# A change to a kernel

A Trainium2 kernel in raw Bass. Each change is traced through the code before it is run; then its result is given, and at the end why.

## The inputs

From the reference program:

~~~python
D_MODEL = 1024
BATCH = 1
SEQ = 256
DEPTH = 1
GRID_W = 64
CTX_LEN = 256
N_MIXERS = 2
MIXER_GDN = 0
MIXER_POOL = 1
N_DIRS = 2
GDN_HEADS = 8
GDN_HEAD_DIM = 128
GDN_KEY_DIM = GDN_HEADS * GDN_HEAD_DIM
GDN_VALUE_DIM = GDN_HEADS * GDN_HEAD_DIM
GDN_QKV_DIM = 2 * GDN_KEY_DIM + GDN_VALUE_DIM
GDN_AB_DIM = N_DIRS * 2 * GDN_HEADS
GDN_PROJ_DIM = GDN_QKV_DIM + GDN_VALUE_DIM + GDN_AB_DIM
CONV_W = 5
CHUNK = 64
POOL_WINDOWS = (2, 4, 8, 16)
POOL_GROUPS = len(POOL_WINDOWS)
POOL_GROUP_DIM = D_MODEL // POOL_GROUPS
N_EXPERTS = 16
EC_CAPACITY_FACTOR = 2
D_EXPERT = 2048
N_MOD = 6
RMS_EPS = 1e-6
DEPTH_2 = 2
Q_BLOCK = 128
D_RNN = 1024
N_RNN_BLOCKS = 8
RNN_BLOCK = D_RNN // N_RNN_BLOCKS
CONV_WIDTH = 4
LRU_C = 8.0
N_HEADS = 16
HEAD_DIM = 64
D_ATTN = N_HEADS * HEAD_DIM
D_FF = 2816
EPS = 1e-6
N_BRANCH = 2
OFF_LRU_X = 0
OFF_LRU_G = OFF_LRU_X + D_RNN
OFF_Q = OFF_LRU_G + D_RNN
OFF_K = OFF_Q + D_ATTN
OFF_V = OFF_K + D_ATTN
OFF_F = OFF_V + D_ATTN
def setup_inputs(seed=0):
    out = dict(first_inputs(seed))
    for name, value in second_inputs(seed + 1).items():
        if name != "x":
            out[name + "_2"] = value
    return out
def setup_inputs(seed=0):
    import zlib
    import numpy as np
    out = dict(_drawn_inputs(seed))
    spreads = {}
    factors = {'ctx': 4.091,
     'c_ctx': 8.0,
     'b_mod': 2.801,
     'norm_mix_g': 8.0,
     'norm_ffn_g': 8.0,
     'gdn_o_gain': 8.0,
     'g_ffn1_2': 4.462,
     'g_mix_2': 4.825,
     'b_gate_2': 8.0,
     'conv_b_2': 2.822,
     'b_a_2': 26.841,
     'b_x_2': 8.0,
     'g_q_2': 8.0,
     'g_k_2': 8.0,
     'g_ffn2_2': 5.088}
    for name, (base, spread) in spreads.items():
        noise = np.random.default_rng([zlib.crc32(name.encode()), seed]).standard_normal(out[name].shape)
        drawn = base * np.exp(spread * noise) if base else spread * noise
        out[name] = __import__('jax').numpy.asarray(drawn.astype(out[name].dtype))
    for name, factor in factors.items():
        out[name] = (out[name] * factor).astype(out[name].dtype)
    return out
~~~

## The kernel

This version passes the check below. Parts that the changes do not touch are left out, as marked.

~~~python
from contextlib import ExitStack
import concourse.bass as bass
from concourse import mybir
ALU = mybir.AluOpType
ACT = mybir.ActivationFunctionType
F32 = mybir.dt.float32
AX_X = mybir.AxisListType.X
P = 128
D = 1024
KC = D // P
T = 256
NT = T // P
# ... lines 13 to 26 left out
AH = 16
HD = 64
# ... lines 29 to 35 left out
C_CAUSAL = 7
# ... lines 37 to 46 left out
        self.sem = {n: ctx.enter_context(nc.semaphore(f"{stage}_{n}")) for n in per_turn}
        self.made = {n: 0 for n in per_turn}
    def next(self, name):
        self.made[name] += 1
        return self.sem[name]
    def value(self, turn, name, count):
        return turn * self.per[name] + count
# ... lines 54 to 65 left out
        def sb(name, shape):
            return ctx.enter_context(nc.sbuf_tensor(name, shape, F32))
        const = env.const
        ident = const[:, C_ID, :]
        ones = const[:, C_ONES, :]
        ring = env.ring
        ps = env.ps
# ... lines 73 to 79 left out
        uT = sb("uT", [P, KC, 2 * T])
# ... lines 81 to 87 left out
        gates = sb("gates", [P, 4, 16])
# ... lines 89 to 117 left out
        S = sb("state", [P, 2, P])
# ... lines 119 to 121 left out
        oT = sb("oT", [P, HEADS, T])
# ... lines 123 to 214 left out
            pe.wait_ge(pre.sem["xn"], 4)
# ... lines 216 to 229 left out
            pe.wait_ge(pre.sem["gates"], 1)
# ... lines 231 to 314 left out
                            pe.wait_ge(hs.sem["S"], hs.value(h, "S", 2 * (c - 1) + d + 1))
# ... lines 316 to 403 left out
                act.wait_ge(hs.sem["v_ps"], hs.value(h, "v_ps", 1))
# ... lines 405 to 426 left out
                act.wait_ge(hs.sem["o_ps"], hs.value(h, "o_ps", 1))
# ... lines 428 to 447 left out
                nc.vector.tensor_scalar(xrow[:, t, :], xrow[:, t, :], stat[:, 0, t:t + 1], None, ALU.mult).then_inc(pre.next("xn"), 1)
# ... lines 449 to 473 left out
            nc.vector.scalar_tensor_tensor(gates[:], gt1[:, 2], -1.0, alog[:].unsqueeze(1).to_broadcast((P, 4, 16)), ALU.mult, ALU.mult).then_inc(pre.next("gates"), 1)
# ... lines 475 to 489 left out
                def link(ins):
                    ins.then_inc(hs.next("dself"), 1)
                    dve.wait_ge(hs.sem["dself"], hs.value(h, "dself", hs.made["dself"]))
# ... lines 493 to 570 left out
                            nc.vector.tensor_copy(S[:, d, :], ps[2 + d][:, 0:P]).then_inc(hs.next("S"), 1)
                        else:
                            nc.vector.scalar_tensor_tensor(S[:, d, :], S[:, d, :], hsc[:, 4, u:u + 1], ps[2 + d][:, 0:P], ALU.mult, ALU.add).then_inc(hs.next("S"), 1)
# ... lines 574 to 604 left out
def first_block_moe(nc, env):
    a = env.inputs
    with ExitStack() as ctx:
        def sb(name, shape):
            return ctx.enter_context(nc.sbuf_tensor(name, shape, F32))
        const, ring, ps, hT, modT, vec = env.const, env.ring, env.ps, env.hT, env.modT, env.vec
        ident = const[:, C_ID, :]
        ones = const[:, C_ONES, :]
        S = EXPERTS * CAP
        G = 4
        GC = D // G
        uT = sb("moe_uT", [P, KC, T])
# ... lines 617 to 621 left out
        mx = sb("aff_stats", [P, 3, NT])
# ... lines 623 to 631 left out
        hid = sb("hidden", [P, 512])
# ... lines 633 to 732 left out
        def _(act):
# ... lines 734 to 738 left out
            for t in range(NT):
                nc.scalar.activation(aff[:, t, :], ps[1][:, t * EXPERTS:(t + 1) * EXPERTS], ACT.Exp, bias=mx[:, 0, t:t + 1],
                                              accum_out=mx[:, 1, t:t + 1]).then_inc(pre.next("m_exp"), 1)
# ... lines 742 to 757 left out
        def _(dve):
            def link(ins):
                ins.then_inc(pre.next("m_self"), 1)
                dve.wait_ge(pre.sem["m_self"], pre.made["m_self"])
# ... lines 762 to 776 left out
            for e in range(EXPERTS):
                if e % 2 == 0:
                    dve.wait_ge(pre.sem["rank_rows_ps"], e // 2 + 1)
                row = ps[(e // 2) % 8][:, (e % 2) * T:(e % 2 + 1) * T]
# ... lines 781 to 832 left out
def layer_plan():
# ... lines 834 to 836 left out
    for name, out, parts in (("w_down1_2", down1, (3, 3, 3, 3, 3, 3, 2, 2)), ("w_down2_2", down2, (4, 3, 3, 3, 3, 3, 3))):
        k = 0
        for n in parts:
# ... lines 840 to 850 stand in the diff
    assert len(plan) % NR == 0
    return plan
# ... lines 853 to 855 left out
V_FFN, V_MIX, V_BG, V_CW, V_CB, V_BA, V_BX, V_LAM, V_GQ, V_GK, V_BF, NVL = (0, 96), 8, 16, 32, 64, 72, 80, 88, 104, 105, 106, 107
# ... lines 857 to 867 left out
def second_block(nc, env, out):
    a = env.inputs
    with ExitStack() as ctx:
        def sb(name, shape):
            return ctx.enter_context(nc.sbuf_tensor(name, shape, F32))
        const, ring, ps, hT = env.const, env.ring, env.ps, env.hT
        ident = const[:, C_ID, :]
# ... lines 875 to 877 left out
        vl = sb("layer_vecs", [P, NVL])
        lam = sb("lru_softplus", [P, 5, KC])
# ... lines 880 to 886 stand in the diff
        xr = sb("lru_x", [P, KC, T])
        sqn = xr
        r = sb("lru_r", [P, KC, T])
# ... lines 890 to 914 stand in the diff
        def full_at(layer, i):
            return layer * (16 * LAYER_SLABS // NR) + 16 * (EXPERTS * EXPERT_SLABS // NR + (i % NR < EARLY_MOD) + i // NR + 1)
# ... lines 917 to 953 left out
        def _(pe):
# ... lines 955 to 958 left out
            with pe.Fori(0, LAYERS) as l:
                pe.wait_ge(ly.sem["layer_done"], ly.value(l, "layer_done", 1))
                slab = [0]
                def take():
                    i = slab[0]
                    pe.wait_ge(env.full[i % NR], full_at(l, i))
                    return ring[:, i % NR, :]
                def used(ins):
                    ins.then_inc(env.slab_free, 1)
                    slab[0] += 1
# ... lines 969 to 971 left out
                            pe.wait_ge(ly.sem["nsq"], ly.value(l, "nsq", 4 * n + k // 2 + 1))
                        i = nc.tensor.matmul(ps[0][:, 0:T], ones, sqn[:, k, :], start=(k == 0), stop=(k == KC - 1))
                    i.then_inc(ly.next("nsum_ps"), 1)
                    pe.wait_ge(ly.sem["xn"], ly.value(l, "xn", 8 * n + 8))
                def columns(x, bank_of, name, before):
                    w = take()
                    for b in range(2):
                        before(b)
                        bank = ps[bank_of(b)]
                        for j in (2 * b, 2 * b + 1):
                            for k in range(KC):
                                i = nc.tensor.matmul(bank[:, (j % 2) * T:(j % 2 + 1) * T], w[:, k * 512 + j * P:k * 512 + (j + 1) * P], x[:, k, :],
                                                     start=(j % 2 == 0 and k == 0), stop=(k == KC - 1), skip_group_check=True)
                        if b == 0:
                            i.then_inc(ly.next(name), 1)
                    return i
                def ffn(n):
                    banks = 2 * FC // 2
                    for s in range(banks // 2):
                        def before(b, s=s):
                            at = 2 * s + b - 4
                            if at >= 0:
                                if at < FC // 2:
                                    pe.wait_ge(ly.sem["gate_act"], ly.value(l, "gate_act", 11 * n + at + 1))
                                else:
                                    pe.wait_ge(ly.sem["hid"], ly.value(l, "hid", 11 * n + at - 11 + 1))
# ... lines 998 to 1002 left out
                        pe.wait_ge(ly.sem["hid"], ly.value(l, "hid", 11 * n + (k0 + nk - 1) // 2 + 1))
# ... lines 1004 to 1017 left out
                for s in range(4):
                    w = take()
                    for b in (2 * s, 2 * s + 1):
                        if b >= 4:
                            pe.wait_ge(ly.sem["qk_norm"], ly.value(l, "qk_norm", b - 3))
                        for j in range(2):
                            jj = 2 * (b % 2) + j
                            for k in range(KC):
                                i = nc.tensor.matmul(ps[b % 4][:, j * T:(j + 1) * T], w[:, k * 512 + jj * P:k * 512 + (jj + 1) * P], uT[:, k, :],
                                                     start=(j == 0 and k == 0), stop=(k == KC - 1), skip_group_check=True)
                        if b % 2 == 0:
                            i.then_inc(ly.next("qk_ps"), 1)
                        else:
# ... lines 1031 to 1036 stand in the diff
                        if s == 0 and t == 1:
                            qk_sums(7)
                        pe.wait_ge(ly.sem["qk_norm"], ly.value(l, "qk_norm", 5 + 2 * s + t))
                        for k in range(KC):
                            i = nc.tensor.matmul(ps[2 * s + t][:, :], uT[:, k, t * P:(t + 1) * P], w[:, k * 512:(k + 1) * 512], start=(k == 0), stop=(k == KC - 1))
# ... lines 1042 to 1122 stand in the diff
                    used(columns(xr, lambda b, s=s: 2 * s + b, "wo_ps", lambda b: None))
                norm(2)
                ffn(1)
                assert slab[0] == LAYER_SLABS
            pe.wait_ge(ly.sem["layer_done"], ly.value(LAYERS, "layer_done", 1))
            for t in range(NT):
                for k in range(KC):
                    i = nc.tensor.transpose(ps[2 * t + k // 4][:, (k % 4) * P:(k % 4 + 1) * P], hT[:, k, t * P:(t + 1) * P], ident)
                    if k % 4 == 3:
# ... lines 1132 to 1138 stand in the diff
            return env.slab_free, l * LAYER_SLABS + SLABS_BEFORE + first_slab + b // 2 + 1
        def through(l, i):
            return l * LAYER_SLABS + SLABS_BEFORE + i + 1
        def two(ap):
            return ap.rearrange("p (k t) -> p k t", k=2)
        @block.scalar
        def _(act):
            with act.Fori(0, LAYERS) as l:
                act.wait_ge(ly.sem["layer_done"], ly.value(l, "layer_done", 1))
                act.wait_ge(ly.sem["vl"], ly.value(l, "vl", 1))
# ... lines 1149 to 1153 left out
                    act.wait_ge(ly.sem["nsum_ps"], ly.value(l, "nsum_ps", n + 1))
# ... lines 1155 to 1159 left out
                act.wait_ge(ly.sem["l_self"], ly.value(l, "l_self", 3))
# ... lines 1161 to 1164 left out
                for b in range(8):
                    act.wait_ge(*bank_of_run(l, "qk_ps", b, S_QK))
# ... lines 1167 to 1169 left out
                    if b >= 1:
                        if b >= 2:
                            act.wait_ge(ly.sem["qk_norm"], ly.value(l, "qk_norm", b - 1))
                        nc.scalar.activation(rnb[:], ps[4 + (b - 1) % 2][:, :], ACT.Sqrt, bias=env.eps[:, 0:1], scale=1.0 / HD).then_inc(ly.next("qk_root"), 1)
# ... lines 1174 to 1232 stand in the diff
        def _(dve):
            dve.wait_ge(pre.sem["lvecs_ps"], 1)
            nc.vector.tensor_copy(vall[:], ps[0][:, 0:LAYERS * P].rearrange("p (l n) -> p l n", l=LAYERS)[:, :, 0:NVL]).then_inc(pre.next("lvecs"), 1)
            dve.wait_ge(pre.sem["lvecs"], 1)
            nc.vector.memset(mx[:, 0, 0, 0:1], 0.0).then_inc(ly.sem["layer_done"], 1)
            with dve.Fori(0, LAYERS) as l:
                dve.wait_ge(ly.sem["layer_done"], ly.value(l, "layer_done", 1))
                def link(ins):
                    ins.then_inc(ly.next("l_self"), 1)
                    dve.wait_ge(ly.sem["l_self"], ly.value(l, "l_self", ly.made["l_self"]))
                nc.vector.tensor_copy(vl[:], vall[:, bass.ds(l, 1), :].rearrange("p o n -> p (o n)")).then_inc(ly.next("vl"), 1)
                dve.wait_ge(ly.sem["vl"], ly.value(l, "vl", 1))
# ... lines 1245 to 1260 left out
                nc.vector.tensor_scalar(lam[:, 4, :], lam[:, 2, :], LRU_C / 2, None, ALU.mult).then_inc(ly.next("lam"), 1)
                def norm(n):
                    c0 = (V_FFN[0], V_MIX, V_FFN[1])[n]
                    dve.wait_ge(ly.sem["nroot"], ly.value(l, "nroot", n + 1))
                    link(nc.vector.reciprocal(rnb[:, 0:T], rnb[:, 0:T]))
                    for k in range(KC):
                        nc.vector.scalar_tensor_tensor(uT[:, k, :], hT[:, k, :], vl[:, c0 + k:c0 + k + 1], rnb[:, 0:T], ALU.mult, ALU.mult).then_inc(ly.next("xn"), 1)
                def ffn(n):
# ... lines 1269 to 1273 left out
                        nc.vector.tensor_tensor(hid[:, c:c + 2, :], two(ps[b % 4][:, :]), hid[:, c:c + 2, :], ALU.mult).then_inc(ly.next("hid"), 1)
                    dve.wait_ge(env.slab_free, through(l, S_DOWN_END[n]))
                    for c in range(4):
                        ins = nc.vector.scalar_tensor_tensor(hT[:, 2 * c:2 * c + 2, :], two(ps[4 + c][:, :]), 0.5, hT[:, 2 * c:2 * c + 2, :], ALU.mult, ALU.add)
# ... lines 1278 to 1283 left out
                for b in range(8):
                    dve.wait_ge(ly.sem["qk_root"], ly.value(l, "qk_root", b + 1))
                    link(nc.vector.reciprocal(rnb[:], rnb[:]))
# ... lines 1287 to 1318 stand in the diff
                    link(nc.vector.tensor_tensor(ig[:, sl, :], ig[:, sl, :], r[:, sl, :], ALU.mult))
                    for n in (2 * c, 2 * c + 1):
# ... lines 1321 to 1344 stand in the diff
                for b in range(4):
                    dve.wait_ge(*bank_of_run(l, "ya_ps", b, S_AO))
                    link(nc.vector.tensor_tensor(gates[:, 8 + 2 * b:10 + 2 * b, :], gates[:, 8 + 2 * b:10 + 2 * b, :], two(ps[4 + b][:, :]), ALU.mult))
                    nc.vector.tensor_tensor(xr[:, 2 * b:2 * b + 2, :], gates[:, 2 * b:2 * b + 2, :], gates[:, 8 + 2 * b:10 + 2 * b, :], ALU.add).then_inc(ly.next("m"), 1)
                for b in range(4):
                    dve.wait_ge(*bank_of_run(l, "wo_ps", b, S_WO))
                    nc.vector.tensor_tensor(hT[:, 2 * b:2 * b + 2, :], two(ps[b][:, :]), hT[:, 2 * b:2 * b + 2, :], ALU.add).then_inc(ly.next("res"), 1)
                norm(2)
                ffn(1).then_inc(ly.next("layer_done"), 1)
# ... lines 1354 to 1359 left out
def build(nc, inputs, out, stages="abc", dbg=None):
    env = Env()
    env.inputs = inputs
    with ExitStack() as ctx:
        env.ctx = ctx
        def sb(name, shape):
            return ctx.enter_context(nc.sbuf_tensor(name, shape, F32))
        env.const = sb("const_masks", [P, N_SHARED, P])
        env.ring = sb("slab_ring", [P, NR, SLAB])
        env.hT = sb("hT", [P, KC, T])
        env.modT = sb("modT", [P, 2, 48])
        env.vec = sb("vec_cols", [P, 216])
        env.eps = sb("eps_col", [P, 1])
        env.ps = [ctx.enter_context(nc.psum_tensor(f"bank{i}", [P, 512], F32)) for i in range(8)]
        env.full = [ctx.enter_context(nc.semaphore(f"slot_full{i}")) for i in range(NR)]
        env.slab_free = env.ctx.enter_context(nc.semaphore("slab_free"))
        env.stage_done = env.ctx.enter_context(nc.semaphore("stage_done"))
# ... lines 1377 to 1379 left out
        env.load = load
# ... lines 1381 to 1384 left out
        env.layer_prefetch = (lambda sp: layer_prefetch(nc, env, sp)) if "c" in stages else (lambda sp: None)
# ... lines 1386 to 1430 left out
def kernel(**inputs):
# ... lines 1432 to 1437 left out
    for name in _INS:
        arrays[f"in_{name}"] = _np.ascontiguousarray(inputs[name])
        aps[name] = nc.dram_tensor(f"in_{name}", arrays[f"in_{name}"].shape, _mybir.dt.float32, kind="ExternalInput").ap()
    arrays["in_masks"] = constants()
    aps["const"] = nc.dram_tensor("in_masks", arrays["in_masks"].shape, _mybir.dt.float32, kind="ExternalInput").ap()
# ... lines 1443 to 1446 left out
~~~

## The check

Each version is built for the chip and then run in the instruction-level simulator with its race detector on. The run must end, and the outputs must be finite and agree with the reference within bounds. A version can fail by a data race, a semaphore race, a deadlock, NaN or inf, wrong values, a read of memory that it has not written, or a refusal by the build. The simulator fills memory that was never written with NaN and refuses most reads of bytes that still belong to an earlier tile.

## Change 1, to the kernel above

~~~diff
--- before.py
+++ after.py
@@ -840,11 +840,13 @@
             out.append((name, "rows", k, n))
             k += n
         assert k == FC
-    w = [("w_in_2", "cols", 2 * D + n * 512, 512) for n in range(6)]
+    w = [("w_in_2", "cols", 2 * D + n * 512, 512) for n in range(4)]
     w += [("w_in_2", "cols", 5 * D, AH)]
+    w += [("w_in_2", "cols", 4 * D + n * 512, 512) for n in range(2)]
     w += [("w_in_2", "cols", n * 512, 512) for n in range(2)]
+    w += [("w_in_2", "cols", D, 512)]
     w += [("w_a_2", "blocks", 0, 8), ("w_x_2", "blocks", 0, 8)]
-    w += [("w_in_2", "cols", D + n * 512, 512) for n in range(2)]
+    w += [("w_in_2", "cols", D + 512, 512)]
     w += [("w_in_2", "cols", 5 * D + AH + n * 512, 512) for n in range(4)]
     w += [(name, "cols", n * 512, 512) for name in ("w_lru_out_2", "w_attn_out_2", "w_o_2") for n in range(2)]
     plan = up1 + down1 + w + up2 + down2
@@ -880,7 +882,7 @@
         uT = sb("layer_uT", [P, KC, T])
         hid = sb("ffn_hidden", [P, FC, T])
         gates = hid[:, 0:16, :]
-        Sx = hid[:, 16:22, :].rearrange("p a b -> p (a b)").rearrange("p (h c) -> p h c", h=4)
+        Sx = hid[:, 16:22, :].rearrange("p a b -> p (a b)").rearrange("p (b h c) -> p b h c", b=2, h=2)
         qn = sb("qnT", [P, KC, T])
         kn = sb("knT", [P, KC, T])
         vtok = sb("v_tokens", [P, NT, D])
@@ -890,25 +892,25 @@
         ig = sb("lru_i", [P, KC, T])
         la = xr
         gl = sb("lru_gelu", [P, KC, T])
-        oT = uT
+        oT = qn
         sqb = sb("qk_squares", [P, 512])
         rnb = sb("rnorms", [P, 512])
         pT = sb("probsT", [P, 384])
         fg = sb("forget", [AH, 3, T])
         cumt = sb("cum_tokens", [P, NT, AH])
-        mx = sb("attn_stats", [P, 3, NT, 4])
+        mx = sb("attn_stats", [P, 2, 3, NT, 2])
         xrow = r[:].rearrange("p k t -> p (k t)")
         s_rows = ctx.enter_context(nc.semaphore("layer_rows_loaded"))
         s_out = ctx.enter_context(nc.semaphore("out_stored"))
         pre = Signals(nc, ctx, "out", {"rows_zero": 0, "lvecs_ps": 0, "lvecs": 0, "outT_ps": 0, "out_rows": 0})
         ly = Signals(nc, ctx, "layer", {
-            "layer_done": 1, "vl": 1, "l_self": 69, "nsq": 12, "nsum_ps": 3, "nroot": 3, "xn": 24,
+            "layer_done": 1, "vl": 1, "l_self": 77, "nsq": 12, "nsum_ps": 3, "nroot": 3, "xn": 24,
             "up_ps": 22, "gate_act": 22, "hid": 22, "res": 8,
             "qk_ps": 4, "qk_sq": 8, "qk_sum_ps": 8, "qk_root": 8, "qk_norm": 8, "v_ps": 2, "v_out": 4,
             "f_in": 1, "f_act": 3, "cum": 1, "cumT_ps": 1, "cumt": 1,
             "lx_ps": 2, "xr0": 4, "xr": 4, "ra_ps": 3, "r": 4, "ix_ps": 3, "i": 4, "lg_ps": 2, "lgelu": 4, "g_ps": 4, "gate": 8,
             "lam_y": 1, "lam": 1, "ix": 4, "lexp": 1, "ltanh": 1, "lsqrt": 1, "lru": 4,
-            "s_ps": 16, "s_masked": 4, "s_max": 4, "s_exp": 4, "p_norm": 4, "pT_ps": 16, "pT": 16, "o_ps": 4, "o_out": 4,
+            "s_ps": 8, "s_masked": 8, "s_max": 8, "s_exp": 8, "p_norm": 8, "pT_ps": 16, "pT": 16, "o_ps": 8, "o_out": 8,
             "yl_ps": 2, "ml": 4, "ya_ps": 2, "m": 4, "wo_ps": 2})
         stage = ctx.enter_context(ExitStack())
         block = stage.enter_context(nc.Block())
@@ -1031,6 +1033,10 @@
                             used(i)
                         if b >= 1:
                             qk_sums(b - 1)
+                w = take()
+                for k in range(KC):
+                    i = nc.tensor.matmul(ps[6][0:AH, 0:T], w[:, k * AH:(k + 1) * AH], uT[:, k, :], start=(k == 0), stop=(k == KC - 1))
+                used(i)
                 for s in range(2):
                     w = take()
                     for t in range(NT):
@@ -1042,81 +1048,100 @@
                         if t == 0:
                             i.then_inc(ly.next("v_ps"), 1)
                     used(i)
-                w = take()
+                def scores(p):
+                    if p:
+                        pe.wait_ge(ly.sem["s_masked"], ly.value(l, "s_masked", p))
+                    for lo, hi, q0 in ((0, P, 0), (P, 384, P)):
+                        for hh in range(2):
+                            r0 = hh * HD
+                            nc.tensor.matmul(ps[4 + hh][:, lo:hi], qn[r0:r0 + HD, p, q0:q0 + P], kn[r0:r0 + HD, p, 0:hi - lo],
+                                             start=(lo == 0), stop=False, skip_group_check=True)
+                    for lo, hi in ((0, P), (P, 384)):
+                        for hh in range(2):
+                            row = ident[0:AH, 2 * p + hh:2 * p + hh + 1].to_broadcast((AH, P))
+                            i = nc.tensor.matmul(ps[4 + hh][:, lo:hi], row, fg[:, 2, 0:hi - lo], start=False, stop=True, skip_group_check=True)
+                    i.then_inc(ly.next("s_ps"), 1)
+                def probs_transposed(p, hh):
+                    if hh == 0:
+                        pe.wait_ge(ly.sem["p_norm"], ly.value(l, "p_norm", p + 1))
+                    pe.wait_ge(ly.sem["pT"], ly.value(l, "pT", 2 * p + hh)) if p + hh else pe.wait_ge(ly.sem["cumt"], ly.value(l, "cumt", 1))
+                    for n in range(3):
+                        i = nc.tensor.transpose(ps[6][:, n * P:(n + 1) * P], Sx[:, p % 2, hh, n * P:(n + 1) * P], ident)
+                    i.then_inc(ly.next("pT_ps"), 1)
+                def head_out(p, hh):
+                    pe.wait_ge(ly.sem["pT"], ly.value(l, "pT", 2 * p + hh + 1))
+                    if hh == 0 and p >= 2:
+                        pe.wait_ge(ly.sem["o_out"], ly.value(l, "o_out", p - 1))
+                    h, r0 = 2 * p + hh, hh * HD
+                    ob = ps[7][r0:r0 + HD, (p % 2) * T:(p % 2 + 1) * T]
+                    nc.tensor.matmul(ob, vtok[:, 0, h * HD:(h + 1) * HD], pT[:, 0:T], start=True, stop=False, skip_group_check=True)
+                    i = nc.tensor.matmul(ob[:, P:], vtok[:, 1, h * HD:(h + 1) * HD], pT[:, T:384], start=False, stop=True, skip_group_check=True)
+                    if hh == 1:
+                        i.then_inc(ly.next("o_ps"), 1)
+                def with_pair(step, x, name, banks, before):
+                    w = take()
+                    if step < 8:
+                        scores(step)
+                    for j in range(4):
+                        if j % 2 == 0:
+                            before(j // 2)
+                        if step and j == 1:
+                            probs_transposed(step - 1, 0)
+                        elif step and j == 2:
+                            head_out(step - 1, 0)
+                            probs_transposed(step - 1, 1)
+                        elif step and j == 3:
+                            head_out(step - 1, 1)
+                        for k in range(KC):
+                            i = nc.tensor.matmul(ps[banks[j // 2]][:, (j % 2) * T:(j % 2 + 1) * T], w[:, k * 512 + j * P:k * 512 + (j + 1) * P], x[:, k, :],
+                                                 start=(j % 2 == 0 and k == 0), stop=(k == KC - 1), skip_group_check=True)
+                        if j == 1:
+                            i.then_inc(ly.next(name), 1)
+                    used(i)
+                def wait_v(s):
+                    return lambda b: pe.wait_ge(ly.sem["v_out"], ly.value(l, "v_out", 2 * s + b + 1))
+                def wait_n(name, n):
+                    return lambda b: pe.wait_ge(ly.sem[name], ly.value(l, name, n + b + 1))
+                pe.wait_ge(ly.sem["cum"], ly.value(l, "cum", 1))
                 pe.wait_ge(ly.sem["qk_norm"], ly.value(l, "qk_norm", 8))
-                for k in range(KC):
-                    i = nc.tensor.matmul(ps[4][0:AH, 0:T], w[:, k * AH:(k + 1) * AH], uT[:, k, :], start=(k == 0), stop=(k == KC - 1))
-                used(i)
-                def lx_before(b, s=0):
-                    pe.wait_ge(ly.sem["f_in"], ly.value(l, "f_in", 1)) if s == 1 else None
-                used(columns(uT, lambda b: 6 + b, "lx_ps", lambda b: None))
-                used(columns(uT, lambda b: 4 + b, "lx_ps", lambda b: lx_before(b, 1)))
+                for t in range(NT):
+                    i = nc.tensor.matmul(ps[6][:, t * AH:(t + 1) * AH], fg[:, 1, t * P:(t + 1) * P], ident[0:AH, 0:AH], start=(t == 0), stop=True,
+                                         skip_group_check=True)
+                i.then_inc(ly.next("cumT_ps"), 1)
+                with_pair(0, uT, "lx_ps", (0, 1), wait_v(0))
+                with_pair(1, uT, "lx_ps", (2, 3), wait_v(1))
+                with_pair(2, uT, "lg_ps", (0, 1), wait_n("xr", 0))
                 for which in range(2):
                     w = take()
                     for n in range(8):
+                        b = n // 2
                         if n % 2 == 0:
                             if which == 0:
-                                pe.wait_ge(ly.sem["xr"], ly.value(l, "xr", (n // 2) + 1))
-                                pe.wait_ge(ly.sem["v_out"], ly.value(l, "v_out", n // 2 + 1))
+                                pe.wait_ge(ly.sem["xr"], ly.value(l, "xr", 4))
+                                if b >= 2:
+                                    pe.wait_ge(ly.sem["lgelu"], ly.value(l, "lgelu", b - 1))
                             else:
-                                pe.wait_ge(ly.sem["xr"], ly.value(l, "xr", 4))
-                        i = nc.tensor.matmul(ps[4 * which + n // 2][:, (n % 2) * T:(n % 2 + 1) * T], w[:, n * P:(n + 1) * P], xr[:, n, :],
+                                pe.wait_ge(ly.sem["r"], ly.value(l, "r", b + 1))
+                        i = nc.tensor.matmul(ps[(2 + b) % 4][:, (n % 2) * T:(n % 2 + 1) * T], w[:, n * P:(n + 1) * P], xr[:, n, :],
                                              start=(n % 2 == 0), stop=True, skip_group_check=True)
                         if n % 2 == 1 and n < 7:
                             i.then_inc(ly.next(("ra_ps", "ix_ps")[which]), 1)
                     used(i)
-                for s in range(2):
-                    used(columns(uT, lambda b, s=s: 2 * s + b, "lg_ps", lambda b, s=s: pe.wait_ge(ly.sem["r"], ly.value(l, "r", 2 * s + b + 1))))
-                for s in range(4):
-                    used(columns(uT, lambda b, s=s: (4 + 2 * s + b) % 8, "g_ps",
-                                 lambda b, s=s: pe.wait_ge(ly.sem["i"], ly.value(l, "i", 2 * s + b + 1)) if s < 2 else pe.wait_ge(ly.sem["lgelu"], ly.value(l, "lgelu", 2 * (s - 2) + b + 1))))
-                pe.wait_ge(ly.sem["cum"], ly.value(l, "cum", 1))
-                pe.wait_ge(ly.sem["gate"], ly.value(l, "gate", 8))
-                for t in range(NT):
-                    i = nc.tensor.matmul(ps[7][:, t * AH:(t + 1) * AH], fg[:, 1, t * P:(t + 1) * P], ident[0:AH, 0:AH], start=(t == 0), stop=True,
-                                         skip_group_check=True)
-                i.then_inc(ly.next("cumT_ps"), 1)
-                for g in range(4):
-                    if g >= 1:
-                        pe.wait_ge(ly.sem["s_masked"], ly.value(l, "s_masked", g))
-                    for hh in range(4):
-                        h = 4 * g + hh
-                        r0, tile = (h % 2) * HD, h // 2
-                        row = ident[0:AH, h:h + 1].to_broadcast((AH, P))
-                        for lo, hi, q0 in ((0, P, 0), (P, 384, P)):
-                            nc.tensor.matmul(ps[hh][:, lo:hi], qn[r0:r0 + HD, tile, q0:q0 + P], kn[r0:r0 + HD, tile, 0:hi - lo],
-                                             start=(lo == 0), stop=False, skip_group_check=True)
-                            i = nc.tensor.matmul(ps[hh][:, lo:hi], row, fg[:, 2, 0:hi - lo], start=False, stop=True, skip_group_check=True)
-                        i.then_inc(ly.next("s_ps"), 1)
-                    pe.wait_ge(ly.sem["p_norm"], ly.value(l, "p_norm", g + 1))
-                    if g == 0:
-                        pe.wait_ge(ly.sem["cumt"], ly.value(l, "cumt", 1))
-                    for hh in range(4):
-                        h = 4 * g + hh
-                        r0 = (h % 2) * HD
-                        n = 4 * g + hh
-                        if n >= 2:
-                            pe.wait_ge(ly.sem["pT"], ly.value(l, "pT", n - 1))
-                        bank = ps[4 + n % 2]
-                        nc.tensor.transpose(bank[:, 0:P], Sx[:, hh, 0:P], ident)
-                        nc.tensor.transpose(bank[:, P:2 * P], Sx[:, hh, P:2 * P], ident)
-                        nc.tensor.transpose(bank[:, 2 * P:3 * P], Sx[:, hh, 2 * P:3 * P], ident).then_inc(ly.next("pT_ps"), 1)
-                        pe.wait_ge(ly.sem["pT"], ly.value(l, "pT", n + 1))
-                        if hh == 0 and g >= 2:
-                            pe.wait_ge(ly.sem["o_out"], ly.value(l, "o_out", g - 1))
-                        ob = ps[6 + g % 2][r0:r0 + HD, (hh // 2) * T:(hh // 2 + 1) * T]
-                        nc.tensor.matmul(ob, vtok[:, 0, h * HD:(h + 1) * HD], pT[:, 0:T], start=(hh < 2), stop=False, skip_group_check=True)
-                        i = nc.tensor.matmul(ob[:, P:], vtok[:, 1, h * HD:(h + 1) * HD], pT[:, T:384], start=False, stop=True, skip_group_check=True)
-                    i.then_inc(ly.next("o_ps"), 1)
-                for s in range(2):
-                    if s == 0:
-                        pe.wait_ge(ly.sem["s_masked"], ly.value(l, "s_masked", 4))
+                with_pair(3, uT, "lg_ps", (2, 3), wait_n("i", 0))
+                with_pair(4, uT, "g_ps", (0, 1), wait_n("i", 2))
+                with_pair(5, uT, "g_ps", (2, 3), wait_n("lgelu", 2))
+                with_pair(6, uT, "g_ps", (0, 1), wait_n("gate", 0))
+                with_pair(7, uT, "g_ps", (2, 3), wait_n("gate", 2))
+                def lo_before(b):
+                    if b == 0:
                         pe.wait_ge(ly.sem["lru"], ly.value(l, "lru", 4))
-                    used(columns(gl, lambda b, s=s: 2 * s + b, "yl_ps", lambda b: None))
+                    pe.wait_ge(ly.sem["gate"], ly.value(l, "gate", 5 + b))
+                with_pair(8, gl, "yl_ps", (0, 1), lo_before)
+                used(columns(gl, lambda b: 2 + b, "yl_ps", lambda b: pe.wait_ge(ly.sem["gate"], ly.value(l, "gate", 7 + b))))
                 for s in range(2):
                     if s == 0:
                         pe.wait_ge(ly.sem["pT"], ly.value(l, "pT", 16))
-                        pe.wait_ge(ly.sem["o_out"], ly.value(l, "o_out", 4))
+                        pe.wait_ge(ly.sem["o_out"], ly.value(l, "o_out", 8))
                     used(columns(oT, lambda b, s=s: 4 + 2 * s + b, "ya_ps", lambda b: None))
                 pe.wait_ge(ly.sem["m"], ly.value(l, "m", 4))
                 for s in range(2):
@@ -1132,7 +1157,7 @@
                         i.then_inc(pre.next("outT_ps"), 1)
         S_UP = (0, 11 + 8 + 17 + 6)
         S_DOWN_END = (11 + 8 - 1, LAYER_SLABS - 1)
-        S_QK, S_V, S_F, S_LX, S_WA, S_WX, S_LG, S_G, S_LO, S_AO, S_WO = 19, 23, 25, 26, 28, 29, 30, 32, 36, 38, 40
+        S_QK, S_F, S_V, S_LX, S_LG0, S_WA, S_WX, S_LG1, S_G, S_LO, S_AO, S_WO = 19, 23, 24, 26, 28, 29, 30, 31, 32, 36, 38, 40
         def bank_of_run(l, name, b, first_slab, before=0):
             if b % 2 == 0:
                 return ly.sem[name], ly.value(l, name, before + b // 2 + 1)
@@ -1174,59 +1199,104 @@
                 act.wait_ge(ly.sem["qk_sum_ps"], ly.value(l, "qk_sum_ps", 8))
                 act.wait_ge(ly.sem["qk_norm"], ly.value(l, "qk_norm", 7))
                 nc.scalar.activation(rnb[:], ps[5][:, :], ACT.Sqrt, bias=env.eps[:, 0:1], scale=1.0 / HD).then_inc(ly.next("qk_root"), 1)
-                for b in range(4):
-                    act.wait_ge(*bank_of_run(l, "v_ps", b, S_V))
-                    nc.scalar.activation(vtok[:, b % 2, (b // 2) * 512:(b // 2 + 1) * 512], ps[b][:, :], ACT.Copy).then_inc(ly.next("v_out"), 1)
                 act.wait_ge(ly.sem["f_in"], ly.value(l, "f_in", 1))
                 for n, (f, s, b) in enumerate(((ACT.Abs, 1.0, 0.0), (ACT.Exp, -1.0, 0.0), (ACT.Ln, 1.0, 1.0))):
                     src = fg[:, 0, :] if n == 0 else fg[:, 1, :]
                     nc.scalar.activation(fg[:, 1, :], src, f, scale=s, bias=b).then_inc(ly.next("f_act"), 1)
                     act.wait_ge(ly.sem["f_act"], ly.value(l, "f_act", n + 1))
                 for b in range(4):
+                    act.wait_ge(*bank_of_run(l, "v_ps", b, S_V))
+                    nc.scalar.activation(vtok[:, b % 2, (b // 2) * 512:(b // 2 + 1) * 512], ps[b][:, :], ACT.Copy).then_inc(ly.next("v_out"), 1)
+                def exps(p):
+                    act.wait_ge(ly.sem["s_max"], ly.value(l, "s_max", p + 1))
+                    for hh in range(2):
+                        for t, (lo, hi) in enumerate(((0, P), (P, 384))):
+                            i = nc.scalar.activation(Sx[:, p % 2, hh, lo:hi], Sx[:, p % 2, hh, lo:hi], ACT.Exp, bias=mx[:, p % 2, 1, t, hh:hh + 1], accum_out=mx[:, p % 2, 2, t, hh:hh + 1])
+                    i.then_inc(ly.next("s_exp"), 1)
+                def probs_out(p, hh):
+                    act.wait_ge(ly.sem["pT_ps"], ly.value(l, "pT_ps", 2 * p + hh + 1))
+                    nc.scalar.activation(pT[:], ps[6][:, 0:384], ACT.Copy).then_inc(ly.next("pT"), 1)
+                def heads_out(p):
+                    act.wait_ge(ly.sem["o_ps"], ly.value(l, "o_ps", p + 1))
+                    nc.scalar.activation(oT[:, p, :], ps[7][:, (p % 2) * T:(p % 2 + 1) * T], ACT.Copy).then_inc(ly.next("o_out"), 1)
+                def lx_out(b):
                     act.wait_ge(*bank_of_run(l, "lx_ps", b, S_LX))
                     for j in range(2):
                         n = 2 * b + j
-                        i = nc.scalar.activation(xr[:, n, :], ps[(6, 7, 4, 5)[b]][:, j * T:(j + 1) * T], ACT.Identity,
+                        i = nc.scalar.activation(xr[:, n, :], ps[b][:, j * T:(j + 1) * T], ACT.Identity,
                                                  scale=vl[:, V_CW + 24 + n:V_CW + 25 + n], bias=vl[:, V_CB + n:V_CB + n + 1])
                     i.then_inc(ly.next("xr0"), 1)
-                for which, (dst, bias, name, dn, s) in enumerate(((r, V_BA, "ra_ps", "r", S_WA), (ig, V_BX, "ix_ps", "i", S_WX))):
+                def lg_out(b):
+                    act.wait_ge(ly.sem["lg_ps"], ly.value(l, "lg_ps", b // 2 + 1)) if b % 2 == 0 else act.wait_ge(env.slab_free, through(l, (S_LG0, S_LG1)[b // 2]))
+                    nc.scalar.activation(gl[:, 2 * b:2 * b + 2, :], two(ps[b][:, :]), ACT.Gelu_apprx_tanh).then_inc(ly.next("lgelu"), 1)
+                def rx_out(which):
+                    dst, bias, name, dn, s = ((r, V_BA, "ra_ps", "r", S_WA), (ig, V_BX, "ix_ps", "i", S_WX))[which]
                     for b in range(4):
                         act.wait_ge(ly.sem[name], ly.value(l, name, b + 1)) if b < 3 else act.wait_ge(env.slab_free, through(l, s))
                         for j in range(2):
                             n = 2 * b + j
-                            i = nc.scalar.activation(dst[:, n, :], ps[4 * which + b][:, j * T:(j + 1) * T], ACT.Sigmoid, bias=vl[:, bias + n:bias + n + 1])
+                            i = nc.scalar.activation(dst[:, n, :], ps[(2 + b) % 4][:, j * T:(j + 1) * T], ACT.Sigmoid, bias=vl[:, bias + n:bias + n + 1])
                         i.then_inc(ly.next(dn), 1)
-                for b in range(4):
-                    act.wait_ge(*bank_of_run(l, "lg_ps", b, S_LG))
-                    nc.scalar.activation(gl[:, 2 * b:2 * b + 2, :], two(ps[b][:, :]), ACT.Gelu_apprx_tanh).then_inc(ly.next("lgelu"), 1)
-                for b in range(8):
+                def gate_out(b):
                     act.wait_ge(*bank_of_run(l, "g_ps", b, S_G))
                     for j in range(2):
                         n = 2 * b + j
-                        i = nc.scalar.activation(gates[:, n, :], ps[(4 + b) % 8][:, j * T:(j + 1) * T], ACT.Sigmoid, bias=vl[:, V_BG + n:V_BG + n + 1])
+                        i = nc.scalar.activation(gates[:, n, :], ps[b % 4][:, j * T:(j + 1) * T], ACT.Sigmoid, bias=vl[:, V_BG + n:V_BG + n + 1])
                     i.then_inc(ly.next("gate"), 1)
-                act.wait_ge(ly.sem["lam"], ly.value(l, "lam", 1))
-                act.wait_ge(ly.sem["r"], ly.value(l, "r", 4))
-                act.wait_ge(ly.sem["ix"], ly.value(l, "ix", 4))
-                for n in range(KC):
-                    i = nc.scalar.activation(la[:, n, :], r[:, n, :], ACT.Exp, scale=lam[:, 3, n:n + 1])
-                i.then_inc(ly.next("lexp"), 1)
-                for n in range(KC):
-                    i = nc.scalar.activation(r[:, n, :], r[:, n, :], ACT.Tanh, scale=lam[:, 4, n:n + 1])
-                i.then_inc(ly.next("ltanh"), 1)
-                act.wait_ge(ly.sem["ltanh"], ly.value(l, "ltanh", 1))
-                nc.scalar.activation(r[:], r[:], ACT.Sqrt).then_inc(ly.next("lsqrt"), 1)
-                for g in range(4):
-                    act.wait_ge(ly.sem["s_max"], ly.value(l, "s_max", g + 1))
-                    for hh in range(4):
-                        for t, (lo, hi) in enumerate(((0, P), (P, 384))):
-                            i = nc.scalar.activation(Sx[:, hh, lo:hi], Sx[:, hh, lo:hi], ACT.Exp, bias=mx[:, 1, t, hh:hh + 1], accum_out=mx[:, 2, t, hh:hh + 1])
-                    i.then_inc(ly.next("s_exp"), 1)
-                    for hh in range(4):
-                        act.wait_ge(ly.sem["pT_ps"], ly.value(l, "pT_ps", 4 * g + hh + 1))
-                        nc.scalar.activation(pT[:], ps[4 + hh % 2][:, 0:384], ACT.Copy).then_inc(ly.next("pT"), 1)
-                    act.wait_ge(ly.sem["o_ps"], ly.value(l, "o_ps", g + 1))
-                    nc.scalar.activation(oT[:, 2 * g:2 * g + 2, :], two(ps[6 + g % 2][:, :]), ACT.Copy).then_inc(ly.next("o_out"), 1)
+                def decay_rates():
+                    act.wait_ge(ly.sem["lam"], ly.value(l, "lam", 1))
+                    act.wait_ge(ly.sem["r"], ly.value(l, "r", 4))
+                    act.wait_ge(ly.sem["ix"], ly.value(l, "ix", 4))
+                    for n in range(KC):
+                        i = nc.scalar.activation(la[:, n, :], r[:, n, :], ACT.Exp, scale=lam[:, 3, n:n + 1])
+                    i.then_inc(ly.next("lexp"), 1)
+                def decay_tanh():
+                    for n in range(KC):
+                        i = nc.scalar.activation(r[:, n, :], r[:, n, :], ACT.Tanh, scale=lam[:, 4, n:n + 1])
+                    i.then_inc(ly.next("ltanh"), 1)
+                def decay_root():
+                    act.wait_ge(ly.sem["ltanh"], ly.value(l, "ltanh", 1))
+                    nc.scalar.activation(r[:], r[:], ACT.Sqrt).then_inc(ly.next("lsqrt"), 1)
+                exps(0)
+                lx_out(0)
+                lx_out(1)
+                exps(1)
+                probs_out(0, 0)
+                lx_out(2)
+                probs_out(0, 1)
+                heads_out(0)
+                lx_out(3)
+                exps(2)
+                probs_out(1, 0)
+                lg_out(0)
+                probs_out(1, 1)
+                heads_out(1)
+                lg_out(1)
+                rx_out(0)
+                rx_out(1)
+                exps(3)
+                decay_rates()
+                probs_out(2, 0)
+                lg_out(2)
+                probs_out(2, 1)
+                heads_out(2)
+                lg_out(3)
+                for step in range(4, 8):
+                    if step > 4:
+                        gate_out(2 * (step - 4) - 1)
+                    if step == 5:
+                        decay_root()
+                    exps(step)
+                    if step == 4:
+                        decay_tanh()
+                    probs_out(step - 1, 0)
+                    gate_out(2 * (step - 4))
+                    probs_out(step - 1, 1)
+                    heads_out(step - 1)
+                gate_out(7)
+                probs_out(7, 0)
+                probs_out(7, 1)
+                heads_out(7)
                 norm(2)
                 ffn(1)
         @block.vector
@@ -1287,32 +1357,45 @@
                     dst, g = (qn, V_GQ) if b < 4 else (kn, V_GK)
                     nc.vector.scalar_tensor_tensor(dst[:, 2 * (b % 4):2 * (b % 4) + 2, :], two(ps[b % 4][:, :]), vl[:, g:g + 1], two(rnb[:]), ALU.mult, ALU.mult).then_inc(ly.next("qk_norm"), 1)
                 dve.wait_ge(env.slab_free, through(l, S_F))
-                nc.vector.tensor_scalar(fg[:, 0, :], ps[4][0:AH, 0:T], vl[0:AH, V_BF:V_BF + 1], None, ALU.add).then_inc(ly.next("f_in"), 1)
+                nc.vector.tensor_scalar(fg[:, 0, :], ps[6][0:AH, 0:T], vl[0:AH, V_BF:V_BF + 1], None, ALU.add).then_inc(ly.next("f_in"), 1)
                 dve.wait_ge(ly.sem["f_act"], ly.value(l, "f_act", 3))
                 link(nc.vector.scalar_tensor_tensor(fg[:, 0, :], fg[:, 0, :], 0.0, fg[:, 1, :], ALU.min, ALU.subtract))
                 link(nc.vector.tensor_tensor_scan(fg[:, 1, :], const[0:AH, C_ONES2:C_ONES2 + 2, :].rearrange("p a b -> p (a b)"), fg[:, 0, :], 0.0, ALU.mult, ALU.add))
                 nc.vector.tensor_scalar(fg[:, 2, :], fg[:, 1, :], -1.0, None, ALU.mult).then_inc(ly.next("cum"), 1)
-                for b in range(4):
+                def taps(b):
                     dve.wait_ge(ly.sem["xr0"], ly.value(l, "xr0", b + 1))
                     for j in range(3):
                         o = 3 - j
                         for m in range(2):
                             n = 2 * b + m
-                            i = nc.vector.scalar_tensor_tensor(xr[:, n, o:T], ps[(6, 7, 4, 5)[b]][:, m * T:(m + 1) * T - o], vl[:, V_CW + 8 * j + n:V_CW + 8 * j + n + 1], xr[:, n, o:T], ALU.mult, ALU.add)
+                            i = nc.vector.scalar_tensor_tensor(xr[:, n, o:T], ps[b][:, m * T:(m + 1) * T - o], vl[:, V_CW + 8 * j + n:V_CW + 8 * j + n + 1], xr[:, n, o:T], ALU.mult, ALU.add)
                         if j < 2:
                             link(i)
                         else:
                             i.then_inc(ly.next("xr"), 1)
-                for c in range(4):
-                    dve.wait_ge(ly.sem["i"], ly.value(l, "i", c + 1))
-                    if c == 3:
-                        dve.wait_ge(env.slab_free, through(l, S_WX))
-                    nc.vector.tensor_tensor(ig[:, 2 * c:2 * c + 2, :], ig[:, 2 * c:2 * c + 2, :], xr[:, 2 * c:2 * c + 2, :], ALU.mult).then_inc(ly.next("ix"), 1)
-                dve.wait_ge(ly.sem["cumT_ps"], ly.value(l, "cumT_ps", 1))
-                nc.vector.tensor_copy(cumt[:], ps[7][:, 0:NT * AH].rearrange("p (t h) -> p t h", t=NT)).then_inc(ly.next("cumt"), 1)
-                dve.wait_ge(ly.sem["cumt"], ly.value(l, "cumt", 1))
+                def masked(p):
+                    dve.wait_ge(ly.sem["s_ps"], ly.value(l, "s_ps", p + 1))
+                    if p >= 2:
+                        dve.wait_ge(ly.sem["pT_ps"], ly.value(l, "pT_ps", 2 * (p - 1)))
+                    sx, m = Sx[:, p % 2], mx[:, p % 2]
+                    for hh in range(2):
+                        h = 2 * p + hh
+                        nc.vector.scalar_tensor_tensor(sx[:, hh, 0:P], ps[4 + hh][:, 0:P], cumt[:, 0, h:h + 1], const[:, C_CAUSAL + 1, :], ALU.add, ALU.add)
+                        i = nc.vector.scalar_tensor_tensor(sx[:, hh, P:384], ps[4 + hh][:, P:384], cumt[:, 1, h:h + 1], const[:, C_CAUSAL:C_CAUSAL + 2, :].rearrange("p a b -> p (a b)"), ALU.add, ALU.add)
+                    i.then_inc(ly.next("s_masked"), 1)
+                    dve.wait_ge(ly.sem["s_masked"], ly.value(l, "s_masked", p + 1))
+                    nc.vector.reduce_max(m[:, 0, 0, :], sx[:, :, 0:P], AX_X)
+                    link(nc.vector.reduce_max(m[:, 0, 1, :], sx[:, :, P:384], AX_X))
+                    nc.vector.tensor_scalar(m[:, 1], m[:, 0], -1.0, None, ALU.mult).then_inc(ly.next("s_max"), 1)
+                def normed(p):
+                    sx, m = Sx[:, p % 2], mx[:, p % 2]
+                    dve.wait_ge(ly.sem["s_exp"], ly.value(l, "s_exp", p + 1))
+                    link(nc.vector.reciprocal(m[:, 2], m[:, 2]))
+                    nc.vector.tensor_tensor(sx[:, :, 0:P], sx[:, :, 0:P], m[:, 2, 0, :].unsqueeze(2).to_broadcast((P, 2, P)), ALU.mult)
+                    nc.vector.tensor_tensor(sx[:, :, P:384], sx[:, :, P:384], m[:, 2, 1, :].unsqueeze(2).to_broadcast((P, 2, 2 * P)), ALU.mult).then_inc(ly.next("p_norm"), 1)
                 def lru(c):
                     if c == 0:
+                        dve.wait_ge(ly.sem["lgelu"], ly.value(l, "lgelu", 4))
                         dve.wait_ge(ly.sem["lsqrt"], ly.value(l, "lsqrt", 1))
                     sl = slice(2 * c, 2 * c + 2)
                     link(nc.vector.scalar_tensor_tensor(r[:, sl, :], la[:, sl, :], 1.0, r[:, sl, :], ALU.add, ALU.mult))
@@ -1321,24 +1404,37 @@
                         i = nc.vector.tensor_tensor_scan(r[:, n, :], la[:, n, :], ig[:, n, :], 0.0, ALU.mult, ALU.add)
                     link(i)
                     nc.vector.tensor_tensor(gl[:, sl, :], gl[:, sl, :], r[:, sl, :], ALU.mult).then_inc(ly.next("lru"), 1)
-                for g in range(4):
-                    for hh in range(4):
-                        h = 4 * g + hh
-                        dve.wait_ge(ly.sem["s_ps"], ly.value(l, "s_ps", 4 * g + hh + 1))
-                        if g >= 1 and hh == 0:
-                            dve.wait_ge(ly.sem["pT_ps"], ly.value(l, "pT_ps", 4 * g))
-                        nc.vector.scalar_tensor_tensor(Sx[:, hh, 0:P], ps[hh][:, 0:P], cumt[:, 0, h:h + 1], const[:, C_CAUSAL + 1, :], ALU.add, ALU.add)
-                        i = nc.vector.scalar_tensor_tensor(Sx[:, hh, P:384], ps[hh][:, P:384], cumt[:, 1, h:h + 1], const[:, C_CAUSAL:C_CAUSAL + 2, :].rearrange("p a b -> p (a b)"), ALU.add, ALU.add)
-                    i.then_inc(ly.next("s_masked"), 1)
-                    dve.wait_ge(ly.sem["s_masked"], ly.value(l, "s_masked", g + 1))
-                    nc.vector.reduce_max(mx[:, 0, 0, :], Sx[:, :, 0:P], AX_X)
-                    link(nc.vector.reduce_max(mx[:, 0, 1, :], Sx[:, :, P:384], AX_X))
-                    nc.vector.tensor_scalar(mx[:, 1], mx[:, 0], -1.0, None, ALU.mult).then_inc(ly.next("s_max"), 1)
-                    lru(g)
-                    dve.wait_ge(ly.sem["s_exp"], ly.value(l, "s_exp", g + 1))
-                    link(nc.vector.reciprocal(mx[:, 2], mx[:, 2]))
-                    nc.vector.tensor_tensor(Sx[:, :, 0:P], Sx[:, :, 0:P], mx[:, 2, 0, :].unsqueeze(2).to_broadcast((P, 4, P)), ALU.mult)
-                    nc.vector.tensor_tensor(Sx[:, :, P:384], Sx[:, :, P:384], mx[:, 2, 1, :].unsqueeze(2).to_broadcast((P, 4, 2 * P)), ALU.mult).then_inc(ly.next("p_norm"), 1)
+                dve.wait_ge(ly.sem["cumT_ps"], ly.value(l, "cumT_ps", 1))
+                nc.vector.tensor_copy(cumt[:], ps[6][:, 0:NT * AH].rearrange("p (t h) -> p t h", t=NT)).then_inc(ly.next("cumt"), 1)
+                dve.wait_ge(ly.sem["cumt"], ly.value(l, "cumt", 1))
+                masked(0)
+                normed(0)
+                taps(0)
+                taps(1)
+                masked(1)
+                normed(1)
+                taps(2)
+                taps(3)
+                masked(2)
+                normed(2)
+                for c in range(4):
+                    dve.wait_ge(ly.sem["i"], ly.value(l, "i", c + 1))
+                    if c == 3:
+                        dve.wait_ge(env.slab_free, through(l, S_WX))
+                    nc.vector.tensor_tensor(ig[:, 2 * c:2 * c + 2, :], ig[:, 2 * c:2 * c + 2, :], xr[:, 2 * c:2 * c + 2, :], ALU.mult).then_inc(ly.next("ix"), 1)
+                for p in (3, 4):
+                    masked(p)
+                    normed(p)
+                masked(5)
+                normed(5)
+                lru(0)
+                masked(6)
+                normed(6)
+                lru(1)
+                lru(2)
+                masked(7)
+                normed(7)
+                lru(3)
                 for b in range(4):
                     dve.wait_ge(*bank_of_run(l, "yl_ps", b, S_LO))
                     nc.vector.tensor_tensor(gates[:, 2 * b:2 * b + 2, :], gates[:, 2 * b:2 * b + 2, :], two(ps[b][:, :]), ALU.mult).then_inc(ly.next("ml"), 1)
~~~

### Trace

1. Hunks in order.
- Plan: the 16-wide forget slab moves ahead of the two v slabs, and one lru-gate slab moves ahead of `w_a_2`.
- `Sx` becomes [P, 2, 2, 384]. `oT` becomes `qn`. `mx` becomes [P, 2, 3, NT, 2].
- Counts: `l_self` 77; `s_ps`, `s_masked`, `s_max`, `s_exp`, `p_norm`, `o_ps` and `o_out` 8.
- PE: the forget product goes to bank 6, before v. Scores use banks 4 and 5, transposes bank 6, head outputs bank 7, projections banks 0 to 3.
- Slab constants are renumbered.
- ACT and DVE: attention pairs are interleaved with the lru and gate work.

2. Slab indices. Up takes 0..10 and down 11..18, then qk 19..22, forget 23, v 24..25, lx 26..27, lg 28, wa 29, wx 30, lg 31, g 32..35, lo 36..37, ao 38..39, wo 40..41. The plan columns 2D..4D, 5D, 4D.., 0.., D, blocks, D+512 give this order, and PE's `take()` calls follow it. The constants `S_F=23, S_V=24, S_LG0=28, S_WA=29, S_WX=30, S_LG1=31` match. The second block still has 23 entries, so `S_UP` of 42 holds.

3. Forget in bank 6. Could an older reader remain? Bank 6 was last used by down1 and read by the DVE residual. The `xn` wait in norm(1) follows that on DVE. DVE reads it at `through(l, S_F)`. PE writes cumT there after `cum` 1, which follows `f_in` on DVE. The transposes write it after `cumt` 1. These are ordered.

4. Startup cycle? ACT now does `f_act` before the v copies. `f_in` needs `qk_norm` 8 and slab 23. `qk_norm` 8 needs qk_sums(7), which PE issues in the v loop at t=1 behind `qk_norm` 6 only. Then `cum`, cumT and `cumt` follow. PE's pair 0 waits `v_out` 1 and 2, which ACT gives before exps(0). No cycle.

5. scores(0) writes banks 4 and 5. ACT's square roots read those, but `qk_norm` 8 was awaited and follows `qk_root` 8. Later, `s_masked` p guards the DVE reads of p-1. Flags: the first lo=0 matmul clears bits in the whole bank. The 128:384 matmul finds clear bits and overwrites, and both row matmuls add. The reordered sequence therefore gives the same sums.

6. Row tiles. The K=64 matmul on rows 64.. fills bank 5, and a K=16 matmul on row 0 later adds there. The PSUM page of the Trainium skill warns about different row tiles in one bank. Here the bank-4 row matmul, on row tile 0, stands between them, whereas the replaced code put the two directly next to each other. The simulator accepted that tighter form, so the new spacing adds no exposure.

7. `Sx` indices. `hid[:,16:22]` holds 1536 floats = 2·2·384, clear of `gates` 0:16. masked(2) reuses buffer 0 after `pT_ps` 2, which is both transposes of pair 0. masked(5) waits 8, masked(7) waits 12: pairs 3 and 5 are finished. `mx` buffer reuse follows normed(p), which awaited `s_exp`. The unchanged memset `mx[:, 0, 0, 0:1]` now covers [P,1,2], which is legal.

8. The single `pT`. probs_out(0,1) overwrites it after `pT_ps` 2. PE issues head_out(0,0) before those transposes, and matmuls complete in program order, so the read is finished. Bank 6 is rewritten only after `pT` 2p+hh. The last: probs_transposed(7,1) waits 15 and head_out(7,1) waits 16.

9. Bank 7 is shared by odd and even pairs. Could head_out(1,0) write it while heads_out(0) reads the other half? The explicit `o_out` wait exists only for p≥2. However head_out(1,0) waits `pT` 3, from probs_out(1,0), which stands after heads_out(0) on ACT. The skill calls ACT strict FIFO, so the read is over. For p=3, `o_out` 2 frees half 1, and `pT` 7 follows heads_out(2). `start=True` clears only bits, and the other half's data is already complete.

10. `oT = qn`. heads_out(p) writes tile p after `o_ps` p+1. scores(p) ran earlier on PE and is the only reader of that tile; scores(p+1) reads tile p+1. `uT` remains intact for the gate projections. The ya product waits `o_out` 8.

11. Projection banks. Pair 0 uses 0,1 (`v_out` 1,2); pair 1 uses 2,3 (`v_out` 3,4); pair 2 uses 0,1 (`xr` 1,2, the last tap read). ra uses 2,3 (`xr` 4), then 0,1 (`lgelu` 1,2). ix repeats them behind `r` b+1. Pair 3 uses 2,3 (`i` 1,2); pair 4 uses 0,1 (`i` 3,4); pair 5 uses 2,3 (`lgelu` 3,4); pair 6 uses 0,1 (`gate` 1,2); pair 7 uses 2,3 (`gate` 3,4). yl waits `gate` 5,6 then 7,8. Every reader's bank formula, `ps[b]`, `(2+b)%4`, `b%4`, agrees.

12. vtok: head_out(0,0) at j=2 comes after `before(1)`, i.e. `v_out` 4, so all four blocks are written.

13. Deadlock, pair 1. ACT: exps(1) needs `s_max` 2. DVE reaches masked(1) after taps(1), fed by lx_out(0) and lx_out(1), both earlier on ACT. lx_out(2) needs `lx_ps` 2 after j=1, which only needs `p_norm` 1. It progresses.

14. Middle, pair 3. rx_out(1) finishes, DVE runs the ix loop, then masked(3) with `s_ps` 4 from scores(3), which waits `s_masked` 3. exps(3) follows, and decay_rates waits `ix` 4, already met. `la = xr` is written after `ix` 4, which includes the wait through `S_WX`, so PE's reads of xr are over. probs_out(2,0) then gets `pT_ps` 5 and lg_out(2) gets `lg_ps` 2.

15. Steps 4..7. exps(4) needs masked(4) with `pT_ps` 6, available. gate_out(1), (3), (5) wait slab ends of pairs 4, 5, 6, whose head outputs need `pT` 8, 10, 12, already issued on ACT. decay_root precedes exps(5), while lru(0) comes after normed(5). masked(6) follows lru(0), which needs only `lgelu` 4 and `lsqrt`. exps(7) waits for lru(1), lru(2) and masked(7); none needs later ACT work. Pair 8 waits `lru` 4; normed(7) needs `s_exp` 8, given earlier. No cycle.

16. Counts. Attention links go from 2·4 to 2·8, hence 69+8=77. `o_ps` increments only at hh=1, 8 in all. `g_ps` 4, `lg_ps` 2, `lx_ps` 2, `yl_ps` 1+1. `s_ps` 8, `pT_ps` 16 and `pT` 16 also match, so the second layer's thresholds are exact.

17. Tail. ya overwrites banks 4..7. `p_norm` 8 implies masked(7) is finished with 4 and 5; `pT` 16 and `o_out` 8 cover 6 and 7. DVE's gates multiply follows `yl_ps`, behind `gate` 5 and more. The old ACT wait on `lam` survives in decay_rates.

18. Weighing. No fault was met. The riskiest new access is PE writing one half of bank 7 beside ACT's read of the other, closed by `pe.wait_ge(ly.sem["pT"], ...)` in head_out, whose increment follows heads_out on ACT. Left-out lines (the prefetch, the start of each ffn) hold some residual risk. A pass is forecast.

Verdict before the run: it passes the check (chance of passing: 88 in 100).

### Result

The version passed the check. It also gave the right result on a Trainium2 chip.

## Why change 1 passed

A near version failed with a data race:

~~~text
RaceCondition: Single-core race (core 0)
WRITE(layer_uT) without proper synchronization with prior op READ(layer_uT) which is PE instruction #5337, but this WRITE is only synchronized with PE instructions through #5336.
Prior Instruction I-3583 :  PE Matmult out=[dt.float32@bank3_set+256:[[512, 128], [1, 256]]] in=[dt.float32@layer_uT_set:[[2048, 128], [1, 256]], dt.float32@slab_ring_set+12672:[[24576, 128], [1, 128]]] start_tensor_calc=False stop_tensor_calc=False tile_size=(128, 128) tile_position=(0, 0) 
[cut]
~~~

From that version to this one:

~~~diff
--- before.py
+++ after.py
@@ -893,5 +893,5 @@
         la = xr
         gl = sb("lru_gelu", [P, KC, T])
-        oT = uT
+        oT = qn
         sqb = sb("qk_squares", [P, 512])
         rnb = sb("rnorms", [P, 512])
~~~

The easiest place to break is where the head outputs go. Attention now runs beside the projections, so `heads_out(0)` writes `oT[:, 0, :]` while PE still has work reading `uT`. ACT waits only for `o_ps` 1, which `head_out(0, 1)` raises in pair 1 at `j == 3`, just before the projection matmuls of that block.

With `oT = uT`, the first of those matmuls reads the tile being overwritten. The message fits. It names bank3+256, which is `(j % 2) * T` in the second bank of (2, 3), with weights at +12672, which is 3·4096 + 3·128, so j=3 and k=0. The write is covered through PE #5336 and the read is #5337, the next instruction. That #5336 is the `o_ps` matmul and that the write is `heads_out(0)` is likely, since the message does not print the write.

With `oT = qn`, the only earlier reader of tile p is `scores(p)`, issued on PE before `head_out(p, 1)`. Matmuls complete in program order, as the Trainium skill's TensorE page states, so `o_ps` p+1 covers those reads. `uT` stays whole for the lru-gate and gate projections.

In the replaced code, `oT = uT` was safe because every projection from `uT` stood before the attention loop on PE. The deciding rule comes from the code and the message: a wait covers PE only through the incrementing instruction.

The trace in hindsight. Step 10 decided it: `qn` tile p has no reader left, and "`uT` remains intact for the gate projections".

Step 4's "behind `qk_norm` 6 only" is not shown by the printed lines: in the v loop `qk_sums(7)` stands before that wait, after the one for 5, and its body, which may hold waits of its own, is left out.

Step 13 is false at "which only needs `p_norm` 1": that block also waits `v_out` 3.

Neither changes the conclusion.

Step 6 leaned on the simulator having accepted the older form, which says nothing about the chip. The correct chip run shows no harm from those row tiles in that run, no more. Step 18 ranked the bank 7 halves as riskiest; the near version failed at the `oT` alias instead. The pass settles the doubt about the left-out prefetch lines for this build.

To carry over. When work that writes an aliased buffer is moved earlier to overlap other work, list every reader of the old contents of the tile being overwritten, issued or still to be issued, and check that the writer's wait covers the last of them, not merely the product being copied out.
